# Moving the low-half preparation of the Strassen-style MLP operands from the Vector engine to the Pool engine, with re-counted semaphores

A Trainium2 kernel in raw Bass, reviewed for correctness before it was run.

## The reference

~~~python
import jax, jax.numpy as jnp
from jax import lax
import numpy as np
D_MODEL = 1024
BATCH = 1
SEQ = 1024
DEPTH = 1
DEC_BATCH = 8
DEC_SEQ = 8
PAST_LEN = 1024
PAGE_SIZE = 128
D_CONV = D_MODEL // 2
CONV_WIDTH = 3
N_HEADS = 8
HEAD_DIM = 64
D_ATT = N_HEADS * HEAD_DIM
D_FF = 4 * D_MODEL
Q_BLOCK = 128
RMS_EPS = 1e-6
SB_BIAS_INIT = -8.0
SPLIT_POINTS = (D_CONV, 2 * D_CONV, 3 * D_CONV,
                3 * D_CONV + D_ATT, 3 * D_CONV + 2 * D_ATT, 3 * D_CONV + 3 * D_ATT,
                3 * D_CONV + 3 * D_ATT + D_MODEL)
D_IN = 3 * D_CONV + 3 * D_ATT + 2 * D_MODEL
kernel_name = "hybrid_shortconv_stickbreaking_step"
def rmsnorm(x, w):
    xf = x.astype(jnp.float32)
    y = xf * lax.rsqrt(jnp.mean(xf * xf, axis=-1, keepdims=True) + RMS_EPS)
    return (y * w.astype(jnp.float32)).astype(x.dtype)
def stick_breaking_block(q, k, v, bias, q_pos, k_pos):
    z = (jnp.einsum('bhqd,bhkd->bhqk', q, k).astype(jnp.float32) * (HEAD_DIM ** -0.5)
         + bias.astype(jnp.float32)[None, :, None, None])
    causal = k_pos[None, :] < q_pos[:, None]
    log_beta = jax.nn.log_sigmoid(z)
    log_stay = jnp.where(causal, log_beta - z, 0.0)
    log_after = lax.cumsum(log_stay, axis=3, reverse=True) - log_stay
    w = jnp.where(causal, jnp.exp(log_beta + log_after), 0.0)
    return jnp.einsum('bhqk,bhkd->bhqd', w.astype(v.dtype), v)
def sb_prompt(q, k, v, bias):
    B, S = q.shape[0], q.shape[1]
    nb = S // Q_BLOCK
    qb = q.reshape(B, nb, Q_BLOCK, N_HEADS, HEAD_DIM).transpose(1, 0, 3, 2, 4)
    kt = k.transpose(0, 2, 1, 3)
    vt = v.transpose(0, 2, 1, 3)
    k_pos = jnp.arange(S)
    def one_block(args):
        q_blk, i = args
        q_pos = i * Q_BLOCK + jnp.arange(Q_BLOCK)
        return stick_breaking_block(q_blk, kt, vt, bias, q_pos, k_pos)
    o = lax.map(one_block, (qb, jnp.arange(nb)))
    return o.transpose(1, 0, 3, 2, 4).reshape(B, S, D_ATT)
def sb_sample(q, k_new, v_new, k_past, v_past, bias):
    B, L = q.shape[0], q.shape[1]
    P = k_past.shape[1]
    kt = jnp.concatenate([k_past, k_new], axis=1).transpose(0, 2, 1, 3)
    vt = jnp.concatenate([v_past, v_new], axis=1).transpose(0, 2, 1, 3)
    q_pos = P + jnp.arange(L)
    k_pos = jnp.arange(P + L)
    o = stick_breaking_block(q.transpose(0, 2, 1, 3), kt, vt, bias, q_pos, k_pos)
    return o.transpose(0, 2, 1, 3).reshape(B, L, D_ATT)
def hybrid_layer(x, conv_prev, k_past, v_past, norm1_w, w_in, conv_w, w_proj_conv,
                 w_proj_attn, att_bias, w_out, norm2_w, w_up, w_down):
    B, L = x.shape[0], x.shape[1]
    h = rmsnorm(x, norm1_w)
    proj = h @ w_in
    b_g, c_g, u, q, k, v, gate_conv, gate_att = jnp.split(proj, SPLIT_POINTS, axis=-1)
    cu = c_g * u
    cu_full = jnp.concatenate([conv_prev, cu], axis=1)
    conv = sum(conv_w[j] * cu_full[:, j:j + L] for j in range(CONV_WIDTH))
    y_conv = (b_g * conv) @ w_proj_conv
    new_conv = cu_full[:, L:]
    q = q.reshape(B, L, N_HEADS, HEAD_DIM)
    k = k.reshape(B, L, N_HEADS, HEAD_DIM)
    v = v.reshape(B, L, N_HEADS, HEAD_DIM)
    if k_past is None:
        o = sb_prompt(q, k, v, att_bias)
    else:
        o = sb_sample(q, k, v, k_past, v_past, att_bias)
    y_att = o @ w_proj_attn
    merged = jax.nn.sigmoid(gate_conv) * y_conv + jax.nn.sigmoid(gate_att) * y_att
    x = x + merged @ w_out
    f = rmsnorm(x, norm2_w) @ w_up
    x = x + jnp.square(jax.nn.relu(f)) @ w_down
    return x, new_conv, k, v
def setup_inputs(seed: int = 0) -> dict:
    key = jax.random.key(seed)
    ks = jax.random.split(key, 20)
    n_pages = PAST_LEN // PAGE_SIZE
    n_used = DEC_BATCH * n_pages
    n_pool = n_used + n_used // 4
    f32 = jnp.float32
    x_prompt = jax.random.normal(ks[0], (BATCH, SEQ, D_MODEL), f32)
    x_sample = jax.random.normal(ks[1], (DEC_BATCH, DEC_SEQ, D_MODEL), f32)
    cache_k = jax.random.normal(ks[2], (DEPTH, n_pool, PAGE_SIZE, N_HEADS, HEAD_DIM), f32)
    cache_v = jax.random.normal(ks[3], (DEPTH, n_pool, PAGE_SIZE, N_HEADS, HEAD_DIM), f32)
    state_conv = jax.random.normal(ks[4], (DEPTH, DEC_BATCH, CONV_WIDTH - 1, D_CONV), f32)
    page_table = jax.random.permutation(ks[5], n_pool)[:n_used].astype(jnp.int32).reshape(DEC_BATCH, n_pages)
    norm1_w = 1.0 + 0.02 * jax.random.normal(ks[6], (DEPTH, D_MODEL), f32)
    w_in = jax.random.normal(ks[7], (DEPTH, D_MODEL, D_IN), f32) * D_MODEL ** -0.5
    conv_w = jax.random.normal(ks[8], (DEPTH, CONV_WIDTH, D_CONV), f32) * CONV_WIDTH ** -0.5
    w_proj_conv = jax.random.normal(ks[9], (DEPTH, D_CONV, D_MODEL), f32) * D_CONV ** -0.5
    w_proj_attn = jax.random.normal(ks[10], (DEPTH, D_ATT, D_MODEL), f32) * D_ATT ** -0.5
    att_bias = SB_BIAS_INIT + 0.1 * jax.random.normal(ks[16], (DEPTH, N_HEADS), f32)
    w_out = jax.random.normal(ks[11], (DEPTH, D_MODEL, D_MODEL), f32) * D_MODEL ** -0.5
    norm2_w = 1.0 + 0.02 * jax.random.normal(ks[12], (DEPTH, D_MODEL), f32)
    w_up = jax.random.normal(ks[13], (DEPTH, D_MODEL, D_FF), f32) * D_MODEL ** -0.5
    w_down = jax.random.normal(ks[14], (DEPTH, D_FF, D_MODEL), f32) * D_FF ** -0.5
    norm_f_w = 1.0 + 0.02 * jax.random.normal(ks[15], (D_MODEL,), f32)
    return {"x_prompt": x_prompt, "x_sample": x_sample, "cache_k": cache_k, "cache_v": cache_v,
            "state_conv": state_conv, "page_table": page_table, "norm1_w": norm1_w, "w_in": w_in,
            "conv_w": conv_w, "w_proj_conv": w_proj_conv, "w_proj_attn": w_proj_attn,
            "att_bias": att_bias, "w_out": w_out,
            "norm2_w": norm2_w, "w_up": w_up, "w_down": w_down, "norm_f_w": norm_f_w}
def reference(x_prompt, x_sample, cache_k, cache_v, state_conv, page_table, norm1_w, w_in,
              conv_w, w_proj_conv, w_proj_attn, att_bias, w_out, norm2_w, w_up, w_down, norm_f_w):
    Bp, S = x_prompt.shape[0], x_prompt.shape[1]
    Bd = x_sample.shape[0]
    n_pages = page_table.shape[1]
    xp, xs = x_prompt, x_sample
    kp_l, vp_l, cp_l, ks_l, vs_l, cs_l = [], [], [], [], [], []
    for l in range(DEPTH):
        w = (norm1_w[l], w_in[l], conv_w[l], w_proj_conv[l], w_proj_attn[l], att_bias[l],
             w_out[l], norm2_w[l], w_up[l], w_down[l])
        conv0 = jnp.zeros((Bp, CONV_WIDTH - 1, D_CONV), xp.dtype)
        xp, cp, kp, vp = hybrid_layer(xp, conv0, None, None, *w)
        kp_l.append(kp.reshape(Bp, S // PAGE_SIZE, PAGE_SIZE, N_HEADS, HEAD_DIM))
        vp_l.append(vp.reshape(Bp, S // PAGE_SIZE, PAGE_SIZE, N_HEADS, HEAD_DIM))
        cp_l.append(cp)
        k_past = cache_k[l][page_table].reshape(Bd, n_pages * PAGE_SIZE, N_HEADS, HEAD_DIM)
        v_past = cache_v[l][page_table].reshape(Bd, n_pages * PAGE_SIZE, N_HEADS, HEAD_DIM)
        xs, cs, kn, vn = hybrid_layer(xs, state_conv[l], k_past, v_past, *w)
        ks_l.append(kn)
        vs_l.append(vn)
        cs_l.append(cs)
    y_prompt = rmsnorm(xp, norm_f_w)
    y_sample = rmsnorm(xs, norm_f_w)
    return (y_prompt, y_sample, jnp.stack(kp_l), jnp.stack(vp_l), jnp.stack(cp_l),
            jnp.stack(ks_l), jnp.stack(vs_l), jnp.stack(cs_l))
_drawn_inputs = setup_inputs
def setup_inputs(seed=0):
    import zlib
    import numpy as np
    out = dict(_drawn_inputs(seed))
    spreads = {}
    factors = {'cache_k': 5.94,
     'cache_v': 4.694,
     'w_proj_attn': 4.687,
     'att_bias': 8.0,
     'norm2_w': 3.39,
     'norm_f_w': 2.846}
    for name, (base, spread) in spreads.items():
        noise = np.random.default_rng([zlib.crc32(name.encode()), seed]).standard_normal(out[name].shape)
        drawn = base * np.exp(spread * noise) if base else spread * noise
        out[name] = __import__('jax').numpy.asarray(drawn.astype(out[name].dtype))
    for name, factor in factors.items():
        out[name] = (out[name] * factor).astype(out[name].dtype)
    return out
~~~

## The kernel before

This version passed the check below.

Parts that the change does not touch are left out, as marked.

~~~python
from contextlib import ExitStack
import collections
import itertools
import concourse.bass as bass
from concourse import mybir
F32 = mybir.dt.float32
F32R = mybir.dt.float32r
I32 = mybir.dt.int32
ALU = mybir.AluOpType
ACT = mybir.ActivationFunctionType
P = 128
EPS = 1e-6
Z_MAX = 40.0
MASKED = -1e30
Q, K, V, C, U, B = range(6)
GRAN = 4
N_CONST = 2
N_COLS_IN = 6
N_IDENT, N_EARLY, N_STEPS = 2, 5, 78
CONV_STEPS = 5
def ds(start, size):
    return bass.ds(start, size)
def hybrid_layer(nc, x_prompt, x_sample, cache_k, cache_v, state_conv, page_table, norm1_w, w_in, conv_w,
                 w_proj_conv, w_proj_attn, att_bias, w_out, norm2_w, w_up, w_down, norm_f_w,
                 y_prompt, y_sample, k_prompt, v_prompt, conv_prompt, k_sample, v_sample, conv_sample):
    _, SEQ, D = x_prompt.shape
    NSEQ, NEW, _ = x_sample.shape
    _, N_POOL, PAGE, NH, HD = cache_k.shape
    N_PAGES = page_table.shape[1]
    DC = state_conv.shape[3]
    D_FF = w_up.shape[2]
    SMP = NSEQ * NEW
    NTOK = SEQ + SMP
    KT = D // P
    NB = SEQ // P
    NPAIR = NH * HD // P
    PAST = N_PAGES * PAGE
    KEYS = PAST + SMP
    NQ = D_FF // D
    NITER = NSEQ // 2
    assert PAGE == P and 2 * HD == P and DC == NPAIR * P and NB == 8 and PAST == 8 * P and 2 * NEW * NSEQ == P
    CH = [(0, 364), (364, 728), (728, NTOK)]
    COL = {Q: 3 * DC, K: 3 * DC + D // 2, V: 3 * DC + D, C: DC, U: 2 * DC, B: 0}
    COL_GC, COL_GA = 3 * DC + 3 * NH * HD, 3 * DC + 3 * NH * HD + D
# ... lines 45 to 59 left out
    with ctx:
# ... lines 61 to 75 left out
        N_OLD = 2 * NSEQ
        N_END = 2 + 2 * NSEQ
        AT_CW = NPAIR * N_OLD
        AT_W2 = AT_CW + 3 * NPAIR
        N_COL = AT_W2 + KT
# ... lines 81 to 89 left out
        WIDE = KT * NTOK
# ... lines 91 to 94 left out
        HW = SEQ + 2 * SMP
# ... lines 96 to 109 left out
        CW = 364
        gst = [place(f"gst{s}", [P, NTOK], F32, r4 + s * 4 * NTOK) for s in range(2)]
        so = [place(f"so{s}", [P, P], F32, r4 + 8 * NTOK + s * 4 * P) for s in range(2)]
        CWB = 4 * 3 * P
# ... lines 114 to 118 left out
        END = max(rest + 3 * CWB + 4 * KT * P + 8, r4 + 8 * NTOK + 8 * P)
        assert END <= nc.sbuf_usable_end
        gb = [place(f"gb{s}", [P, NTOK], F32, r3 + s * 4 * NTOK) for s in range(KT)]
        gates = nc.dram_tensor("gates", [2 * KT, P, NTOK], F32, kind="Internal").ap()
        convs = nc.dram_tensor("convs", [2, P, NTOK], F32, kind="Internal").ap()
        HS = SEQ // 2
        ROW = 4 * HS
        N_WAY = 7
# ... lines 127 to 144 left out
        N_RING = 5
        while len(spare) < 2 * N_RING:
            spare.append((END + 31) // 32 * 32)
            END = spare[-1] + ROW
# ... lines 149 to 168 left out
        NV = 2 + SEQ + NSEQ * (2 + NEW)
        NZ, NT = 4, 2
# ... lines 171 to 186 left out
        TILE = 4 * NEW
# ... lines 188 to 203 left out
        ps = ctx.enter_context(nc.psum_tensor("ps", [P, 8 * 512], F32))
        X_LOADS = [(0, 1), (1, 2), (2, 3), (3, 4), (4, 6), (6, NB), (NB, NB + 1)]
        W1_BANK = 2
        AHEAD_X = 3
        N_WARM, N_SPREAD = 4, 1
        N_BETWEEN = [2, 7, 8]
        X_PARTS = [((0, 512), (512, D)), ((0, D),)]
        X_BANK = [4 + 2 * (b % 2) for b in range(NB + 1)]
        def bank(b, a=0, e=512):
            return ps[:, b * 512 + a:b * 512 + e]
        ZB, TURN, AVB = 3, 5, 7
        SUM = (2, 7)
        credits = []
        def sem(name, credit=0):
            s = ctx.enter_context(nc.semaphore(name))
# ... lines 219 to 228 left out
        passed = sem("passed")
        x_in = [sem(f"x_in{s}") for s in range(len(X_LOADS))]
        x_squared, x_root, x_rec, x_scaled, x_turned, xh_done, xl_done = (
            sem(n) for n in ("x_squared", "x_root", "x_rec", "x_scaled", "x_turned", "xh_done", "xl_done"))
# ... lines 233 to 257 left out
        new_z_read, s_zc = sem("new_z_read"), sem("s_zc")
        s_exp, s_sp, s_suffix, s_arg, s_w = (sem(n) for n in ("s_exp", "s_sp", "s_suffix", "s_arg", "s_w"))
        swt_made = sem("swt_made")
        so_full, so_copied, so_made = sem("so_full"), sem("so_copied"), sem("so_made")
        gate_done, gate_free = sem("gate_done"), sem("gate_free")
        gate_out = [sem(f"gate_out{s}") for s in range(2)]
        gate_in = [sem(f"gate_in{s}") for s in range(KT)]
        b_hi, b_lo = sem("b_hi"), sem("b_lo")
        sig_made = sem("sig_made")
        proj_done = sem("proj_done")
        gated_c, gated_a = sem("gated_c"), sem("gated_a")
        m_made, m_hi, m_lo = sem("m_made"), sem("m_hi"), sem("m_lo")
        x1_in = [sem(f"x1_in{p}") for p in range(3)]
        step_done = sem("step_done")
        step_free = sem("step_free", 6)
        low_zeroed, low_moved, low_added = (sem(n) for n in ("low_zeroed", "low_moved", "low_added"))
        n_squared, n_root, n_rec, n_scaled, n_turned = (sem(n) for n in ("n_squared", "n_root", "n_rec", "n_scaled", "n_turned"))
        y_hi, y_lo = sem("y_hi"), sem("y_lo")
        hf_made, sum_made, op_hi, op_lo = (sem(n) for n in ("hf_made", "sum_made", "op_hi", "op_lo"))
        d_in, t_made, d_hi, d_lo = (sem(n) for n in ("d_in", "t_made", "d_hi", "d_lo"))
        end_hi, end_lo, end_few, end_w_hi, end_w_lo = (sem(n) for n in ("end_hi", "end_lo", "end_few", "end_w_hi", "end_w_lo"))
        wf_in, wf_made = sem("wf_in"), sem("wf_made")
        f_squared, f_half, f_root, f_rec, y_made = (sem(n) for n in ("f_squared", "f_half", "f_root", "f_rec", "y_made"))
        y_out = sem("y_out")
        UNITS = 2 * NB
        UNIT = [(h, t) for top in range(NB - 1, 0, -2) for h in range(2) for t in (top, top - 1)]
        def width(u):
            return (UNIT[u][1] + 1) * P
        def groups(u):
            n = width(u) // P
            return [(a, min(a + GRAN, n)) for a in range(0, n, GRAN)]
        def has(u):
            return 0 <= u < UNITS
        def is_pair_end(u):
            return has(u) and u % 2 == 1
        order = []
        pending, pending_from = [], [0]
# ... lines 295 to 304 left out
        def unit_slot(i, n, fill):
# ... lines 306 to 316 left out
            else:
# ... lines 318 to 321 left out
                for what in turns_of(n):
                    if what == "suffix" and has(n - 1) and n > 2:
                        order.append(("suffix", i, n - 1))
                    elif what == "low" and has(n - 3):
                        order.extend(("low", i, n - 3, j) for j in range(len(groups(n - 3))))
                    elif what == "cap" and has(n + 1):
                        order.append(("cap", i, n + 1))
# ... lines 329 to 334 left out
            if pending and n > pending_from[0] and n != TAIL - 1:
                order.append(pending.pop(0))
                if order[-1][0] == "conv" and order[-1][2] == 0:
                    order.append(pending.pop(0))
            if is_pair_end(n - 4) and "out" not in turns_of(n):
                order.append(("out", i, n - 4))
            fill()
            if is_pair_end(n - 3):
                order.extend(("av", i, n - 3, j) for j in range(len(groups(n - 3))))
            if has(n - 2):
                order.extend(("turn", i, n - 2, j) for j in range(len(groups(n - 2))))
        FIRST, LAST = 2, UNITS + 3
        TAIL = UNITS - 4
        N_SHORT = 4
        N_LATE = 8
        AHEAD = 0.95
# ... lines 351 to 354 left out
        def head_pair(i):
# ... lines 356 to 361 left out
            def dense_halves(n):
                seen = sum(work(m) for m in range(FIRST, n + 1))
                while n >= FIRST and len(late) < 2 * N_LATE and seen * 2 * N_LATE >= (len(late) + 1) * total * AHEAD:
                    half = len(late) % 2
                    chunk = next(dense) if half == 0 else late[-1][2:]
# ... lines 367 to 434 left out
        N_GATE = 2 * 3 * 2 * KT
# ... lines 436 to 447 left out
        N_BESIDE = 2 * (LAST + 1 - TAIL) - N_SHORT
        BEGIN = N_BESIDE + 3
# ... lines 450 to 493 left out
        S_TURNS = [e for e in order if e[0] in ("page", "s_turn_w", "s_new", "s_out")]
        s_no = {e: n for n, e in enumerate(S_TURNS)}
        DENSE = [e[1:] for e in order if e[0] in ("dense", "first_half")]
        dense_no = {e: n for n, e in enumerate(DENSE)}
        FREED = [e for e in DENSE if e[1] not in (V, C)]
        free_no = {e: n for n, e in enumerate(FREED)}
        HIGH = [e for e in DENSE if e[1] in (Q, K)]
        high_no = {e: n for n, e in enumerate(HIGH)}
        FIRST_BANK = {Q: (0, 0, 2), K: (1, 1, 1)}
        AFTER = {(Q, 1): (Q, 0), (K, 1): (K, 0), (K, 2): (K, 1), (V, 0): (Q, 1), (V, 1): (K, 2), (V, 2): (Q, 2)}
        def dense_bank(i, k, c):
            return FIRST_BANK[k][c] if i == 0 and k in (Q, K) else c
        TURNS = [e for e in order if e[0] in ("k_out", "v_out", "turn")]
        turn_no = {e: n for n, e in enumerate(TURNS)}
        W_TURNS = [e for e in order if e[0] == "turn"]
        w_no = {e: n for n, e in enumerate(W_TURNS)}
        AVS = [e for e in order if e[0] == "av"]
# ... lines 511 to 514 left out
        N_DENSE = 18
# ... lines 516 to 545 left out
        SB = 2 + SEQ
# ... lines 547 to 550 left out
        K_APART = 6 * P
# ... lines 552 to 564 left out
        PASSES = [((6, 7, 8), (0, 1)), ((0, 1, 2), (0, 1)), ((3, 4, 5), (0, 1))]
        FINAL = (0, 1, 2, 3, 8, 4, 5, 6, 7)
        IN_TURN = [b for blocks_, halves_ in PASSES for b in blocks_]
# ... lines 568 to 573 left out
                beside_tile = {0: [("norm", x), ("turn_y", x), ("norm", y)], 2: [("turn_y", y), ("norm", z)],
                               5 if z == NB else 4: [("turn_y", z)]}
            for q in range(KT):
                tail.append(("rows", p, q))
                tail.extend(beside_tile.get(q, ()))
        x, y, z = PASSES[-1][0]
        FIRST_UP = [(0, 0), (0, 2), (1, 0), (1, 2), (0, 1), (1, 1)]
        tail += [("norm", x), ("norm", y), ("up", 0, 0), ("turn_y", x), ("norm", z), ("turn_y", y),
                 ("up", 0, 2), ("up", 1, 0), ("relu", 0, 0), ("relu", 0, 2), ("turn_y", z),
                 ("up", 1, 2), ("relu", 1, 0), ("up", 0, 1), ("relu", 1, 2), ("up", 1, 1),
                 ("relu", 0, 1), ("relu", 1, 1)]
        def xn_of(b):
            return xn[max(0, place_of[b] - 5)]
        def turn_at(b):
            return (4 if b == PASSES[-1][0][1] else 6) * 512
        N_TWIN = D_FF // (2 * P)
        LAST_TWIN = N_TWIN - 1
        PREP = (0, "few0", "few1", 1, 6, 3, 4, 2, 5)
        prep_no = {(n, x): n * len(PREP) + k for n in range(LAST_TWIN) for k, x in enumerate(PREP)}
        BESIDE_UP = (2, 2, 2, 2, 1, 0)
        X_SET = (0, 2, 4, 6)
        TARGET = ((0, 0), (0, 0), (0, 1), (1, 1), (1, 1), (0, 1), (1, 0))
        BEFORE = {1: 0, 4: 3, 5: 2}
        def prod_bank(p, b):
            return b if p in X_SET else 4 + b
        FEW_BANK = 7
        UP_BANK = (4, 5, 6, 0, 1, 7)
        for n in range(1, N_TWIN):
            tail += [("sum", n - 1, k) for k in range(4)]
            todo = list(PREP)
            for m in range(6):
                e = 2 * n + m // 3, m % 3
                tail += [("up", *e), ("relu", *e)]
                for _ in range(BESIDE_UP[m]):
                    tail.append(("prep", n - 1, todo.pop(0)))
            assert not todo
            if n == LAST_TWIN:
                tail.append(("end_prep",))
            tail += [("prod", n - 1, 0), ("few", n - 1, 0)]
            tail += [("prod", n - 1, p) for p in range(1, N_WAY)]
            tail.append(("few", n - 1, 1))
        tail += [("end_few",), ("wf_spread",)]
        for k, b in enumerate(FINAL):
# ... lines 617 to 622 left out
        TILES = list(dict.fromkeys(e if e[0] == "rows" else e[:2] for e in tail if e[0] in ("rows", "up")))
        tile_no = {e: n for n, e in enumerate(TILES)}
        N_OUT = 3 * KT
        step_no, done_no, tile_end, read_no = {}, {}, {}, {}
        done = 0
        def is_read(key):
            read_no[key] = len(read_no) + 1 + 6
        for e in tail:
            if e[0] == "up":
                step_no[e] = len(step_no)
                done += 1
                done_no[e] = tile_end[e[:2]] = done
            elif e[0] == "relu":
                is_read(("up", *e[1:]))
            elif e[0] == "prod":
                for q in range(2):
                    done += 1
                    done_no["prod", e[1], e[2], q] = done
                    is_read(("prod", e[1], e[2], q))
            elif e[0] in ("few", "block"):
                done += 1
                done_no[e] = done
                is_read(e)
            elif e[0] == "rows":
                _, p, q = e
                if q == 0:
                    for b, h in itertools.product(*PASSES[p]):
                        step_no["out", b, h] = len(step_no)
                if q == KT - 1:
                    for b, h in itertools.product(*PASSES[p]):
# ... lines 653 to 658 left out
        OUT_STEPS = [t for t in step_no if t[0] == "out"]
        assert all(read_no[t] == step_no[t] + 1 + 6 for t in OUT_STEPS)
        assert all(read_no["up", *c] == step_no["up", *c] + 1 + 6 for c in FIRST_UP)
        LAST_UP = tile_end["up", 2 * N_TWIN - 1]
        BLOCKS = [e for e in tail if e[0] == "block"]
        BLOCK_BANK = (4, 5, 0, 1, 2, 3)
# ... lines 665 to 668 left out
        def up_bank_read(j, c):
# ... lines 670 to 673 left out
            if n < 0:
                return read_no[(("up", 0, 1), ("up", 1, 1), ("up", 1, 1), ("up", 0, 0), ("up", 0, 2), ("up", 1, 1))[m]]
            return read_no[(("prod", n, 5, 0), ("prod", n, 5, 0), ("prod", n, 5, 1), ("prod", n, 6, 0), ("prod", n, 6, 0), ("few", n, 1))[m]]
        def prod_bank_read(n, p, q):
            if p == 0 and q == 0:
# ... lines 679 to 691 left out
        OP_LAST = [("few", 0)] + [("prod", p, 1) for p in range(1, 5)] + [("few", 1), ("prod", 6, 1), ("few", 1)]
        N_OP = len(OP_LAST)
# ... lines 694 to 696 left out
        SUM_AT = {3: 0, 4: 1, 2: 2, 5: 3}
        def op_source(n, x):
            if x in SUM_AT:
                return sums_[SUM_AT[x]][:, :]
            return {0: hf[n % 2][0][:, 0:HS], 1: hf[n % 2][1][:, 0:HS], 6: hf[n % 2][1][:, HS:SEQ]}[x]
        CYCLES = range(LAST_TWIN)
        N_SOON = 5
# ... lines 704 to 708 left out
        def gate_no(e):
            return 3 * e[1] + e[2]
        def apart(eng):
            eng.sem_inc(passed, 1)
        def p1_over(eng):
            eng.wait_ge(o_made, NPAIR * NB)
            eng.wait_ge(dense_free, 12 * NPAIR + 3)
            eng.wait_ge(turned_used, len(AVS))
            for s in range(2):
                eng.wait_ge(stage_out[s], 48 * NPAIR + 1)
# ... lines 719 to 887 left out
        def _(pool):
# ... lines 889 to 892 left out
            def step(ins):
                steps[0] += 1
                ins.then_inc(const_step, 1)
                pool.wait_ge(const_step, steps[0])
            step(g.memset(ident[:, :], 1.0))
            step(g.affine_select(out=ident[:, :], in_=ident[:, :], compare_op=ALU.is_equal, fill=0.0, base=0,
# ... lines 899 to 904 left out
            def split(t2, s, used, behind=None):
                pool.wait_ge(raw_in[s], t2 * 32 + 32)
                if used is not None:
                    pool.wait_ge(*used)
                if behind is not None:
                    pool.wait_ge(arg_made, behind[0] * UNITS + behind[1] + 1)
                apart(pool)
                g.tensor_copy(wh[s][:, :], raw[s][:, :]).then_inc(w_hi, 1)
                return s
            def split_lo(s, t, behind=None):
                pool.wait_ge(w_hi, t + 1)
                if behind is not None:
                    pool.wait_ge(arg_made, behind[0] * UNITS + behind[1] + 1)
                apart(pool)
                g.tensor_tensor(wl[s][:, :], raw[s][:, :], f32(wh[s][:, :]), ALU.subtract).then_inc(w_split, 1)
            for t in range(2):
                split(0, t, None)
# ... lines 922 to 924 left out
            for m in range(P // NEW):
# ... lines 926 to 930 left out
                step(g.affine_select(out=cap, in_=cap, compare_op=ALU.is_ge, fill=1.0, base=NEW - 1 + NEW * m,
                                     pattern=[[0, NEW]], channel_multiplier=-1))
                if m not in (0, 2):
                    step(g.tensor_tensor(cap_of(n), cap_of(n), cap, ALU.mult))
            step(g.tensor_scalar(ones[:, 0:2 * NEW], ones[:, 0:2 * NEW], MASKED, Z_MAX, ALU.mult, ALU.add))
# ... lines 936 to 963 left out
            def tail_tile(n):
                used = (proj_done, 3 * KT - 3 + 3 * n) if n < 2 else (step_done, tile_end[TILES[n - 2]])
                high, low = wh[n % 2], wl[n % 2]
                pool.wait_ge(raw_in[n % 3], 32 * (n // 3 + 1 + (T1 if n % 3 < 2 else 0)))
                pool.wait_ge(*used)
                apart(pool)
                g.tensor_copy(high[:, :], raw[n % 3][:, :]).then_inc(w_hi, 1)
                pool.wait_ge(w_hi, 2 * T1 + n + 1)
                apart(pool)
                g.tensor_tensor(low[:, :], raw[n % 3][:, :], f32(high[:, :]), ALU.subtract).then_inc(w_split, 1)
            def down_op(n, k):
                b11, b12 = raw_d[0][:, 0:HS], raw_d[0][:, HS:D]
                b21, b22 = raw_d[1][:, 0:HS], raw_d[1][:, HS:D]
                of = N_OP * n + k
                if k == 0:
                    pool.wait_ge(d_in, 32 * n + 32)
                    if n == 0:
                        pool.wait_ge(step_done, tile_end["up", 1])
                if of >= N_RING:
                    pool.wait_ge(step_done, op_used(of - N_RING))
                apart(pool)
                if k == 2:
                    g.tensor_tensor(tw[0][:, :], b12, b11, ALU.subtract).then_inc(t_made, 1)
                    pool.wait_ge(t_made, 4 * n + 1)
                    g.tensor_tensor(tw[1][:, :], b22, tw[0][:, :], ALU.subtract).then_inc(t_made, 1)
                    pool.wait_ge(t_made, 4 * n + 2)
                elif k == 4:
                    g.tensor_tensor(tw[0][:, :], b22, b12, ALU.subtract).then_inc(t_made, 1)
                    pool.wait_ge(t_made, 4 * n + 3)
                elif k == 6:
                    g.tensor_tensor(tw[1][:, :], b21, tw[1][:, :], ALU.subtract).then_inc(t_made, 1)
                    pool.wait_ge(t_made, 4 * n + 4)
                src = (b11, b21, tw[1][:, :], tw[0][:, :], tw[0][:, :], b22, tw[1][:, :], b12)[k]
                high, low = d_hi_at[of % N_RING][:, :], d_lo_at[of % N_RING][:, :]
                g.tensor_copy(high, src).then_inc(d_hi, 1)
                pool.wait_ge(d_hi, of + 1)
                g.tensor_tensor(low, src, f32(high), ALU.subtract).then_inc(d_lo, 1)
                pool.wait_ge(d_lo, of + 1)
            for n in range(N_OUT + 4):
                tail_tile(n)
            for n in CYCLES:
                for k in range(N_SOON):
                    down_op(n, k)
                if 2 * n + 4 < 2 * N_TWIN:
                    tail_tile(N_OUT + 2 * n + 4)
                for k in range(N_SOON, N_OP):
                    down_op(n, k)
                if 2 * n + 5 < 2 * N_TWIN:
                    tail_tile(N_OUT + 2 * n + 5)
            pool.wait_ge(d_in, 32 * LAST_TWIN + 32)
            pool.wait_ge(step_done, LAST_UP)
            for s in range(2):
                g.tensor_copy(end_wh[s][:, :], raw_d[s][:, :]).then_inc(end_w_hi, 1)
                pool.wait_ge(end_w_hi, s + 1)
                g.tensor_tensor(end_wl[s][:, :], raw_d[s][:, :], f32(end_wh[s][:, :]), ALU.subtract).then_inc(end_w_lo, 1)
            for s in range(2):
                pool.wait_ge(end_hi, s + 1)
                g.tensor_tensor(end_l[s][:, :], hf[LAST_TWIN % 2][s][:, 0:SEQ], f32(end_h[s][:, 0:SEQ]), ALU.subtract).then_inc(end_lo, 1)
        @block.tensor
        def _(pe):
            mm, tr = nc.tensor.matmul, nc.tensor.transpose
            def product(out, w, lo_w, ks, mov_h, mov_l, cols, first=True, last=True):
                n = len(ks)
                for a, k in enumerate(ks):
                    x = slice(k * NTOK + cols[0], k * NTOK + cols[1])
# ... lines 1029 to 1299 left out
            for e in tail:
                if e[0] == "rows":
# ... lines 1302 to 1310 left out
                    if k < KT - 1:
                        steps = [(part_, *pair) for part_ in ("high", "low") for pair in pairs]
                    else:
                        steps = [("high", *pairs[0])]
                        for a in range(len(pairs)):
                            steps += [("high", *pair) for pair in pairs[a + 1:a + 2]] + [("low", *pairs[a])]
                    for parts, b, h in steps:
                        if parts == "low" and (b, h) == pairs[0]:
                            pe.wait_ge(w_split, base + n + 1)
                        ins = out_rows(b, h, k, high[:, h * 512:h * 512 + 512], low[:, h * 512:h * 512 + 512], parts)
                        if k == KT - 1 and "low" in parts:
                            ins.then_inc(step_done, 1)
                    if k < KT - 1:
                        ins.then_inc(step_done, 1)
                elif e[0] == "prod":
                    _, n, p = e
                    of, onto = N_OP * n + p, p not in (0, 1, 3)
                    w, lo_w = d_hi_at[of % N_RING][:, :], d_lo_at[of % N_RING][:, :]
                    pe.wait_ge(op_lo, prep_no[n, p] + 1)
                    pe.wait_ge(d_lo, of + 1)
                    for q in range(2):
                        pe.wait_ge(step_free, prod_bank_read(n, p, q))
                        for b in (2 * q, 2 * q + 1):
                            out, x = bank(prod_bank(p, b)), slice(b * P, b * P + P)
                            mm(out, a_hi[p][:, x], w, start=not onto, stop=False, skip_group_check=onto)
                            mm(out, a_lo[p][:, x], w, start=False, stop=False, skip_group_check=onto)
                            ins = mm(out, a_hi[p][:, x], lo_w, start=False, stop=True, skip_group_check=onto)
                        ins.then_inc(step_done, 1)
                elif e[0] == "few":
                    _, n, h = e
                    pe.wait_ge(op_lo, prep_no[n, "few1"] + 1)
                    pe.wait_ge(step_free, few_bank_read(n, h))
                    for s, k in enumerate(((0, 1), (7, 5))[h]):
                        of = N_OP * n + k
                        pe.wait_ge(d_lo, of + 1)
                        mm(bank(FEW_BANK), few[s][:, :], d_hi_at[of % N_RING][:, :], start=s == 0, stop=False)
                        ins = mm(bank(FEW_BANK), few[s][:, :], d_lo_at[of % N_RING][:, :], start=False, stop=s == 1)
                    ins.then_inc(step_done, 1)
                elif e[0] == "block":
                    _, b, h = e
                    t = BLOCKS.index(e)
                    out = bank(BLOCK_BANK[t % 6])
                    pe.wait_ge(step_free, block_bank_read(t))
                    for s in range(2):
                        if t < 2:
                            pe.wait_ge(end_w_lo, s + 1)
                            pe.wait_ge(end_lo, s + 1)
                        if b == NB:
                            pe.wait_ge(end_few, s + 1)
# ... lines 1360 to 1366 left out
                elif e[0] == "turn_y":
# ... lines 1368 to 1374 left out
                    else:
                        pe.wait_ge(step_free, len(OUT_STEPS) + 6 if place_of[b] else 6)
                    for f in range(KT):
                        ins = tr(ps[:, at + f * P:at + f * P + n], x[0:n, f * P:f * P + P], ident[0:n, 0:n])
# ... lines 1379 to 1391 left out
        def _(act):
            A = nc.scalar.activation
# ... lines 1394 to 1452 left out
            for e in order:
# ... lines 1454 to 1517 left out
                elif e[0] == "out":
                    _, i, u = e
                    h = UNIT[u][0]
                    act.wait_ge(turned_used, av_no[("av", i, u, len(groups(u)) - 1)] + 1)
                    if i * NB + u // 2:
                        act.wait_ge(o_made, i * NB + u // 2)
# ... lines 1524 to 1584 left out
            for e in tail:
# ... lines 1586 to 1608 left out
                elif e[0] == "relu":
                    _, j, c = e
                    x = hf[j // 2 % 2][j % 2][:, T3[c][0]:T3[c][1]]
                    act.wait_ge(step_free, read_no["up", j, c])
                    A(x, x, ACT.Square).then_inc(hf_made, 1)
                elif e[0] == "prep":
                    _, n, x = e
                    act.wait_ge(hf_made, 6 * n + 6)
                    if x in ("few0", "few1"):
                        s = int(x[-1])
                        if n:
                            act.wait_ge(step_done, done_no["few", n - 1, 1])
                        A(few[s][:, 0:SMP], hf[n % 2][s][:, SEQ:NTOK], ACT.Copy).then_inc(op_hi, 1)
                    else:
                        if n:
                            act.wait_ge(step_done, done_no["prod", n - 1, x, 1])
                        if x in SUM_AT:
                            act.wait_ge(sum_made, 4 * n + SUM_AT[x] + 1)
                        A(a_hi[x][:, :], op_source(n, x), ACT.Copy).then_inc(op_hi, 1)
                elif e[0] == "end_prep":
                    act.wait_ge(hf_made, 6 * N_TWIN)
                    act.wait_ge(step_done, LAST_UP)
                    for s in range(2):
                        A(end_h[s][:, 0:NTOK], hf[LAST_TWIN % 2][s][:, :], ACT.Copy).then_inc(end_hi, 1)
                elif e[0] == "wf_spread":
                    act.wait_ge(wf_in, 16)
                    act.wait_ge(step_free, read_no["few", LAST_TWIN - 1, 1])
                    for h in range(2):
                        A(bank(6 + h), wfb[:, h * 512:h * 512 + 512], ACT.Copy).then_inc(wf_made, 1)
# ... lines 1638 to 1662 left out
        def _(v):
            V_ = nc.vector
# ... lines 1665 to 1750 left out
            for e in order:
# ... lines 1752 to 1758 left out
                elif e[0] == "x_block":
# ... lines 1760 to 1762 left out
                    V_.tensor_tensor(blocks(xl, NTOK)[:, :, b * P:b * P + n], blocks(ps[:, at:at + D])[:, :, 0:n],
                                     f32(blocks(xh, NTOK)[:, :, b * P:b * P + n]), ALU.subtract).then_inc(xl_done, 1)
                elif e[0] == "x_root":
                    scale_rows(e[1])
# ... lines 1767 to 1771 left out
                elif e[0] == "cap":
# ... lines 1773 to 1777 left out
                    if u >= NZ:
                        v.wait_ge(turn_full, turn_no["turn", i, u - NZ, len(groups(u - NZ)) - 1] + 1)
                    bias = bias_p[:, ds(i * 2 + h, 1)]
                    if W > P:
# ... lines 1782 to 1784 left out
                elif e[0] == "suffix":
                    u = e[2]
                    W = width(u)
# ... lines 1788 to 1790 left out
                    v.wait_ge(suffix_made, i * UNITS + u + 1)
                    V_.tensor_tensor(zc[u % NZ][:, 0:W], zc[u % NZ][:, 0:W], sp[u % 2][:, 0:W], ALU.subtract).then_inc(arg_made, 1)
                elif e[0] == "low":
                    u, j = e[2:]
# ... lines 1795 to 1799 left out
                    V_.tensor_tensor(blocks(tl[s], 2 * P)[:, 0:z - a, x:x + P], blocks(bank(TURN + turn_no[turn] % 2, 0, (z - a) * P)),
                                     f32(blocks(th[s], 2 * P)[:, 0:z - a, x:x + P]), ALU.subtract).then_inc(tl_made, 1)
                elif e[0] == "v_split":
                    m = 3 + e[2]
                    s = m % 2
                    v.wait_ge(stage_made, i * 6 + m + 1)
                    if e[2] < 2:
# ... lines 1807 to 1809 left out
                        v.wait_ge(vh_made, i * 2 + e[2] + 1)
                        V_.tensor_tensor(dst[:, :, 1:3, :], src, f32(dst[:, :, 0:4:3, :]), ALU.subtract).then_inc(v_made, 1)
                    else:
                        V_.tensor_copy(vs[:, ds(i * P, P)], stage[s][0:SMP, 0:P]).then_inc(v_made, 1)
# ... lines 1814 to 1845 left out
                elif e[0] == "b_split":
                    x = b_part(e[1])
                    v.wait_ge(b_hi, e[1] + 1)
                    V_.tensor_tensor(bl[:, x], br[:, b_source(e[1])], f32(bh[:, x]), ALU.subtract).then_inc(b_lo, 1)
                elif e[0] == "b_split_sample":
                    v.wait_ge(b_hi, KT + 1)
                    V_.tensor_tensor(b_sample(bl), b_sample(br), f32(b_sample(bh)), ALU.subtract).then_inc(b_lo, 1)
                elif e[0] == "s_suffix":
                    j = e[1]
# ... lines 1855 to 1857 left out
                    v.wait_ge(s_suffix, j + 1)
                    V_.tensor_tensor(zs_c[:, :], zs_c[:, :], sp_s[:, :], ALU.subtract).then_inc(s_arg, 1)
                elif e[0] == "s_out":
                    _, j, n = e
# ... lines 1862 to 1869 left out
            def m_low(d):
                f, (a, z) = d // 3, CH[d % 3]
                v.wait_ge(m_hi, d + 1)
                m, e = gb[2 * f % KT], min(z, SEQ)
                ins = V_.tensor_tensor(ml[:, f * SEQ + a:f * SEQ + e], m[:, a:e], f32(mh[:, f * HW + a:f * HW + e]), ALU.subtract)
                if z > e:
                    ins = V_.tensor_tensor(mh[:, f * HW + z:f * HW + z + SMP], m[:, e:z], f32(mh[:, f * HW + e:f * HW + z]), ALU.subtract)
                ins.then_inc(m_lo, 1)
            for d in range(3 * KT):
# ... lines 1879 to 1916 left out
            for e in tail:
# ... lines 1918 to 1922 left out
                elif e[0] == "prod":
                    for q in range(2):
                        add_pair(e[1], e[2], q)
                elif e[0] == "few":
                    add_rows(e, NB, e[2], bank(FEW_BANK))
                elif e[0] == "block":
                    add_rows(e, e[1], e[2], bank(BLOCK_BANK[BLOCKS.index(e) % 6]))
                elif e[0] == "norm":
                    b = e[1]
# ... lines 1932 to 1937 left out
                    V_.reciprocal(r[0:n, 2:3], r[0:n, 1:2]).then_inc(n_rec, 1)
                elif e[0] == "turn_y":
                    b = e[1]
                    n = rows_in(b)
                    at = turn_at(b)
                    for f in range(KT):
                        if f % 4 == 0:
                            v.wait_ge(y_hi, 2 * place_of[b] + f // 4 + 1)
                        x = slice(f * NTOK + b * P, f * NTOK + b * P + n)
                        ins = V_.scalar_tensor_tensor(out=yl[:, x], in0=ps[:, at + f * P:at + f * P + n], scalar=w2c[:, f:f + 1],
                                                      in1=f32(yh[:, x]), op0=ALU.mult, op1=ALU.subtract)
                        if f % 4 == 3:
                            ins.then_inc(y_lo, 1)
                elif e[0] == "relu":
                    _, j, c = e
                    (a, z), n = T3[c], j // 2
                    if n >= 2:
                        v.wait_ge(op_hi, len(PREP) * (n - 1))
                    v.wait_ge(step_done, done_no["up", j, c])
                    V_.tensor_scalar(hf[n % 2][j % 2][:, a:z], bank(up_bank(j, c), 0, z - a), 0.0, None, ALU.max).then_inc(step_free, 1)
                elif e[0] == "sum":
                    _, n, k = e
                    top, low = ([t[:, 0:HS] for t in hf[n % 2]], [t[:, HS:SEQ] for t in hf[n % 2]])
                    if k == 0:
                        v.wait_ge(hf_made, 6 * n + 6)
                        v.wait_ge(op_hi, len(PREP) * n)
                    if k == 2:
                        v.wait_ge(sum_made, 4 * n + 1)
                    elif k == 3:
                        v.wait_ge(sum_made, 4 * n + 3)
                    one, op, other = ((low[0], ALU.add, low[1]), (top[0], ALU.subtract, low[0]),
                                      (sums_[0][:, :], ALU.subtract, top[0]), (top[1], ALU.subtract, sums_[2][:, :]))[k]
                    V_.tensor_tensor(sums_[k][:, :], one, other, op).then_inc(sum_made, 1)
                elif e[0] == "prep":
                    _, n, x = e
                    v.wait_ge(op_hi, prep_no[n, x] + 1)
                    if x in ("few0", "few1"):
                        s = int(x[-1])
                        V_.tensor_tensor(few[s][:, SMP:2 * SMP], hf[n % 2][s][:, SEQ:NTOK], f32(few[s][:, 0:SMP]), ALU.subtract).then_inc(op_lo, 1)
                    else:
                        V_.tensor_tensor(a_lo[x][:, :], op_source(n, x), f32(a_hi[x][:, :]), ALU.subtract).then_inc(op_lo, 1)
                elif e[0] == "end_few":
                    for s in range(2):
                        v.wait_ge(end_hi, s + 1)
                        V_.tensor_tensor(end_h[s][:, NTOK:HW], hf[LAST_TWIN % 2][s][:, SEQ:NTOK], f32(end_h[s][:, SEQ:NTOK]),
                                         ALU.subtract).then_inc(end_few, 1)
                elif e[0] == "wf_spread":
                    v.wait_ge(wf_made, 2)
                elif e[0] == "final":
                    b = e[1]
                    n, r, i = rows_in(b), stat[b], FINAL.index(b)
                    if b == NB:
                        v.wait_ge(step_free, read_no["block", b, 1])
                        add_low(b, low_rows[0:SMP, :], 2)
                    v.wait_ge(f_root, i + 1)
                    V_.reciprocal(r[0:n, 2:3], r[0:n, 1:2]).then_inc(f_rec, 1)
                    v.wait_ge(f_rec, i + 1)
                    scale_part(b, x1[0:n, b * D:(b + 1) * D], ps[0:n, 6 * 512:8 * 512])
                elif e[0] == "final_half":
                    _, b, h = e
                    r = stat[b]
                    if h == 0:
                        v.wait_ge(f_squared, len(FINAL))
                        V_.tensor_scalar(half_sums[:, 1:2], r[:, 0:1], 1.0 / D, EPS, ALU.mult, ALU.add).then_inc(f_half, 1)
                    else:
                        v.wait_ge(f_root, len(FINAL))
                        V_.reciprocal(r[:, 2:3], r[:, 1:2]).then_inc(f_rec, 1)
                        v.wait_ge(f_rec, len(FINAL))
                        for a in range(2):
                            scale_part(b, x1[:, part(b, a)], bank(6 + a))
INPUTS = ["x_prompt", "x_sample", "cache_k", "cache_v", "state_conv", "page_table", "norm1_w", "w_in", "conv_w",
          "w_proj_conv", "w_proj_attn", "att_bias", "w_out", "norm2_w", "w_up", "w_down", "norm_f_w"]
def kernel(**inputs):
# ... lines 2011 to 2021 left out
    for name in INPUTS:
        a = np.ascontiguousarray(inputs[name])
        arrays["in_" + name] = a
        args.append(nc.dram_tensor("in_" + name, a.shape, mybir.dt.from_np(a.dtype), kind="ExternalInput").ap())
    for name, shape in shapes:
        args.append(nc.dram_tensor("out_" + name, shape, F32, kind="ExternalOutput").ap())
# ... lines 2028 to 2031 left out
~~~

## The change

In the up/down part of the MLP, each cycle needs seven operands split into a high part `a_hi[x]` and a low part `a_lo[x]`. The change takes the seven subtractions that form `a_lo[x]` off the busy Vector engine and interleaves them with the Pool engine's weight preparation in `down_op`. The Vector engine keeps the two small sample-row lows, which get their own semaphore `few_lo`. `op_lo` now counts only the Pool's lows, and the PE waits and the Vector guards on reusing `hf` and `sums_` are rewritten to match.

~~~diff
--- before.py
+++ after.py
@@ -272,9 +272,9 @@
         step_free = sem("step_free", 6)
         low_zeroed, low_moved, low_added = (sem(n) for n in ("low_zeroed", "low_moved", "low_added"))
         n_squared, n_root, n_rec, n_scaled, n_turned = (sem(n) for n in ("n_squared", "n_root", "n_rec", "n_scaled", "n_turned"))
         y_hi, y_lo = sem("y_hi"), sem("y_lo")
-        hf_made, sum_made, op_hi, op_lo = (sem(n) for n in ("hf_made", "sum_made", "op_hi", "op_lo"))
+        hf_made, sum_made, op_hi, op_lo, few_lo = (sem(n) for n in ("hf_made", "sum_made", "op_hi", "op_lo", "few_lo"))
         d_in, t_made, d_hi, d_lo = (sem(n) for n in ("d_in", "t_made", "d_hi", "d_lo"))
         end_hi, end_lo, end_few, end_w_hi, end_w_lo = (sem(n) for n in ("end_hi", "end_lo", "end_few", "end_w_hi", "end_w_lo"))
         wf_in, wf_made = sem("wf_in"), sem("wf_made")
         f_squared, f_half, f_root, f_rec, y_made = (sem(n) for n in ("f_squared", "f_half", "f_root", "f_rec", "y_made"))
@@ -588,8 +588,9 @@
             return (4 if b == PASSES[-1][0][1] else 6) * 512
         N_TWIN = D_FF // (2 * P)
         LAST_TWIN = N_TWIN - 1
         PREP = (0, "few0", "few1", 1, 6, 3, 4, 2, 5)
+        LOWS = tuple(x for x in PREP if x not in ("few0", "few1"))
         prep_no = {(n, x): n * len(PREP) + k for n in range(LAST_TWIN) for k, x in enumerate(PREP)}
         BESIDE_UP = (2, 2, 2, 2, 1, 0)
         X_SET = (0, 2, 4, 6)
         TARGET = ((0, 0), (0, 0), (0, 1), (1, 1), (1, 1), (0, 1), (1, 0))
@@ -1000,11 +1001,19 @@
                 g.tensor_tensor(low, src, f32(high), ALU.subtract).then_inc(d_lo, 1)
                 pool.wait_ge(d_lo, of + 1)
             for n in range(N_OUT + 4):
                 tail_tile(n)
+            def low_of(n, x):
+                pool.wait_ge(op_hi, prep_no[n, x] + 1)
+                apart(pool)
+                g.tensor_tensor(a_lo[x][:, :], op_source(n, x), f32(a_hi[x][:, :]), ALU.subtract).then_inc(op_lo, 1)
             for n in CYCLES:
                 for k in range(N_SOON):
                     down_op(n, k)
+                    for x in LOWS[2 * k - 3:2 * k - 1] if k >= 2 else ():
+                        low_of(n, x)
+                for x in LOWS[2 * N_SOON - 3:] + LOWS[:0]:
+                    low_of(n, x)
                 if 2 * n + 4 < 2 * N_TWIN:
                     tail_tile(N_OUT + 2 * n + 4)
                 for k in range(N_SOON, N_OP):
                     down_op(n, k)
@@ -1325,9 +1334,9 @@
                 elif e[0] == "prod":
                     _, n, p = e
                     of, onto = N_OP * n + p, p not in (0, 1, 3)
                     w, lo_w = d_hi_at[of % N_RING][:, :], d_lo_at[of % N_RING][:, :]
-                    pe.wait_ge(op_lo, prep_no[n, p] + 1)
+                    pe.wait_ge(op_lo, len(LOWS) * n + LOWS.index(p) + 1)
                     pe.wait_ge(d_lo, of + 1)
                     for q in range(2):
                         pe.wait_ge(step_free, prod_bank_read(n, p, q))
                         for b in (2 * q, 2 * q + 1):
@@ -1337,9 +1346,9 @@
                             ins = mm(out, a_hi[p][:, x], lo_w, start=False, stop=True, skip_group_check=onto)
                         ins.then_inc(step_done, 1)
                 elif e[0] == "few":
                     _, n, h = e
-                    pe.wait_ge(op_lo, prep_no[n, "few1"] + 1)
+                    pe.wait_ge(few_lo, 2 * n + 2)
                     pe.wait_ge(step_free, few_bank_read(n, h))
                     for s, k in enumerate(((0, 1), (7, 5))[h]):
                         of = N_OP * n + k
                         pe.wait_ge(d_lo, of + 1)
@@ -1952,16 +1961,18 @@
                     _, j, c = e
                     (a, z), n = T3[c], j // 2
                     if n >= 2:
                         v.wait_ge(op_hi, len(PREP) * (n - 1))
+                        v.wait_ge(op_lo, len(LOWS) * (n - 1))
                     v.wait_ge(step_done, done_no["up", j, c])
                     V_.tensor_scalar(hf[n % 2][j % 2][:, a:z], bank(up_bank(j, c), 0, z - a), 0.0, None, ALU.max).then_inc(step_free, 1)
                 elif e[0] == "sum":
                     _, n, k = e
                     top, low = ([t[:, 0:HS] for t in hf[n % 2]], [t[:, HS:SEQ] for t in hf[n % 2]])
                     if k == 0:
                         v.wait_ge(hf_made, 6 * n + 6)
                         v.wait_ge(op_hi, len(PREP) * n)
+                        v.wait_ge(op_lo, len(LOWS) * n)
                     if k == 2:
                         v.wait_ge(sum_made, 4 * n + 1)
                     elif k == 3:
                         v.wait_ge(sum_made, 4 * n + 3)
@@ -1969,14 +1980,12 @@
                                       (sums_[0][:, :], ALU.subtract, top[0]), (top[1], ALU.subtract, sums_[2][:, :]))[k]
                     V_.tensor_tensor(sums_[k][:, :], one, other, op).then_inc(sum_made, 1)
                 elif e[0] == "prep":
                     _, n, x = e
-                    v.wait_ge(op_hi, prep_no[n, x] + 1)
                     if x in ("few0", "few1"):
                         s = int(x[-1])
-                        V_.tensor_tensor(few[s][:, SMP:2 * SMP], hf[n % 2][s][:, SEQ:NTOK], f32(few[s][:, 0:SMP]), ALU.subtract).then_inc(op_lo, 1)
-                    else:
-                        V_.tensor_tensor(a_lo[x][:, :], op_source(n, x), f32(a_hi[x][:, :]), ALU.subtract).then_inc(op_lo, 1)
+                        v.wait_ge(op_hi, prep_no[n, x] + 1)
+                        V_.tensor_tensor(few[s][:, SMP:2 * SMP], hf[n % 2][s][:, SEQ:NTOK], f32(few[s][:, 0:SMP]), ALU.subtract).then_inc(few_lo, 1)
                 elif e[0] == "end_few":
                     for s in range(2):
                         v.wait_ge(end_hi, s + 1)
                         V_.tensor_tensor(end_h[s][:, NTOK:HW], hf[LAST_TWIN % 2][s][:, SEQ:NTOK], f32(end_h[s][:, SEQ:NTOK]),
~~~

## The check

The check is the build for the chip, then a run in the instruction-level simulator with its race detector on. The run must end, and the outputs must be finite and agree with the reference within bounds. The ways it can end:

A. it passes
B. a data race: two accesses to the same memory (SBUF, PSUM or DRAM) that nothing orders, a PSUM bank conflict among them
C. a semaphore race: a wait that different increments can meet, or an increment or clear that is not ordered with a wait and can change what the wait sees
D. deadlock or hang: instructions wait on each other for ever, whether the build finds the cycle, the simulator stops, or the run times out
E. NaN or inf turns up in an output or on the way
F. wrong values: finite, but they differ from the reference by more than the check allows
G. a read of memory that was never written or still holds another tile's data, or an access out of bounds
H. the build refuses the kernel: no space, an operand or instruction that the hardware rules do not allow, or a check of the builder such as low-precision accumulation
I. the chip stops the program with an error

## The review, before the run

**Counts of `op_lo`.** This is the riskiest part, because one semaphore moved to another engine and changed its numbering. `LOWS` is `PREP` without the two few entries: (0, 1, 6, 3, 4, 2, 5), seven entries. Every consumer assumes seven increments per cycle: `pe.wait_ge(op_lo, len(LOWS) * n + LOWS.index(p) + 1)`, `v.wait_ge(op_lo, len(LOWS) * n)` in "sum", and `len(LOWS) * (n - 1)` in "relu".

The producer is the Pool loop, with `N_SOON = 5`. The slice `LOWS[2 * k - 3:2 * k - 1] if k >= 2` gives:
- k=2: `LOWS[1:3]` = (1, 6)
- k=3: `LOWS[3:5]` = (3, 4)
- k=4: `LOWS[5:7]` = (2, 5)

The remainder `LOWS[2 * N_SOON - 3:] + LOWS[:0]` is `LOWS[7:]` plus an empty slice, so it is empty. `LOWS[0]`, operand 0, is never passed to `low_of`. Each cycle posts six increments, not seven, and `a_lo[0]` has no writer left, since the Vector branch was removed.

**PE in cycle 0.** Products run p = 0..6.
- p=0 needs 1. It is released by operand 1's low and multiplies whatever lies in `a_lo[0]`.
- p=1 needs 2, p=2 needs 6, p=3 needs 4 and p=4 needs 5. All are met, and the operand read has been written in each case.
- p=5 is at index 6 and needs 7. The semaphore stands at 6.

**Can cycle 1 supply the seventh increment?**
- Pool must first pass `down_op(1, 2)`, which is `of` = 10. It waits for `op_used(5)`, whose last use is `("few", 1)` of cycle 0. The PE issues that after prod 6, behind the blocked prod 5.
- Even past that point, `low_of(1, 1)` needs `op_hi` >= 9 + 3 + 1 = 13. ACT has posted 9, and its next prep follows relu (4, 0). That relu needs up (4, 0) from the PE, which is also behind the blocked product.
- Vector waits for prod (0, 5) in `add_pair`, and behind that for `op_lo` >= 7 in sum (1, 0).

PE, Pool, ACT and Vector therefore close a cycle with no outside increment.

**Stale operand.** prod (0, 0) reads `a_lo[0]` before the stall. The placement lines are not shown. SBUF is packed tightly and reused by phase, so old finite data is more likely than never-written bytes. If that row was never written, a NaN or uninitialised read would come first.

**Checked and sound:**
- `few_lo`: two Vector increments per cycle against `2 * n + 2`.
- High part before low: `low_of` waits `op_hi` >= `prep_no[n, x] + 1`, and ACT posts in `PREP` order.
- Sums: ACT waits `sum_made` before posting `op_hi`, so Pool's read of `sums_` is ordered transitively.
- Reuse of `a_lo[x]`: ACT waits `done_no["prod", n - 1, x, 1]` before `op_hi`, so Pool writes after the last matmul read.
- Reuse of `hf` and `sums_`: the new Vector guards on `op_lo` would cover Pool's reads if the count were seven.
- Cycle 0 weight ring: `down_op(0, 5..7)` need few (0, 0), prod 1 and prod 2. All of them complete.
- Hardware rules: the Trainium skill's PSUM page bars GpSimd from PSUM. `hf`, `sums_`, `a_hi` and `a_lo` are matmul or copy operands outside `ps`, so that rule does not bar the engine move.
- Numerics: the same subtraction on the same operands.

The place that deserves the least trust is the pair of slices of `LOWS` in the Pool loop.

Chances: A 2%, B 3%, C 1%, D 85%, E 3%, F 2%, G 3%, H 1%, I 0%.

Forecast: D

## The result

The version read memory that it had not written, or went out of bounds.

~~~text
RuntimeError: Attempt to read data for sbuf tensor a_lo0_103 (id: 60) accessed memory that's potentially conflicting with
  - mh_67 (line 69, 
~~~

## The repair

A later version passed the same check. Against the failing version:

~~~diff
--- before.py
+++ after.py
@@ -1003,22 +1003,20 @@
             for n in range(N_OUT + 4):
                 tail_tile(n)
             def low_of(n, x):
                 pool.wait_ge(op_hi, prep_no[n, x] + 1)
                 apart(pool)
                 g.tensor_tensor(a_lo[x][:, :], op_source(n, x), f32(a_hi[x][:, :]), ALU.subtract).then_inc(op_lo, 1)
             for n in CYCLES:
                 for k in range(N_SOON):
                     down_op(n, k)
-                    for x in LOWS[2 * k - 3:2 * k - 1] if k >= 2 else ():
+                    for x in LOWS[max(0, 2 * k - 3):max(0, 2 * k - 1)]:
                         low_of(n, x)
-                for x in LOWS[2 * N_SOON - 3:] + LOWS[:0]:
-                    low_of(n, x)
                 if 2 * n + 4 < 2 * N_TWIN:
                     tail_tile(N_OUT + 2 * n + 4)
                 for k in range(N_SOON, N_OP):
                     down_op(n, k)
                 if 2 * n + 5 < 2 * N_TWIN:
                     tail_tile(N_OUT + 2 * n + 5)
             pool.wait_ge(d_in, 32 * LAST_TWIN + 32)
             pool.wait_ge(step_done, LAST_UP)
             for s in range(2):
~~~

## Why

The Pool engine never writes `a_lo[0]`, although the PE still reads it. The change removed the Vector branch that wrote every `a_lo[x]` and gave the work to `low_of` on the Pool engine. `LOWS` is `PREP` without the two few entries, so it is (0, 1, 6, 3, 4, 2, 5).

The fault is in two loop headers:

`for x in LOWS[2 * k - 3:2 * k - 1] if k >= 2 else ():`
`for x in LOWS[2 * N_SOON - 3:] + LOWS[:0]:`

With `N_SOON = 5`:
- k=0 and k=1 give nothing.
- k=2 gives `LOWS[1:3]`, which is (1, 6).
- k=3 gives (3, 4), and k=4 gives (2, 5).
- The second loop gives `LOWS[7:]` plus `LOWS[:0]`, both empty.

Index 0 falls outside every slice. Operand 0 has no writer, and each cycle would post six increments of `op_lo` where its waits count on seven.

The order of events follows. In the tail, the first product is `("prod", 0, 0)`, ahead of the other products. It waits `pe.wait_ge(op_lo, len(LOWS) * n + LOWS.index(p) + 1)`, which is 1 for n=0, p=0. The first increment comes from `low_of(0, 1)`, so operand 1's low releases operand 0's product.

The PE then runs `mm(out, a_lo[p][:, x], w, start=False, stop=False, skip_group_check=onto)` on `a_lo[0]`. The tool refuses a read of `a_lo0_103` because it accessed memory that potentially conflicts with `mh_67`. `mh` belongs to the earlier merge phase, where `m_low` uses it. Since `a_lo[0]` was never written, those bytes still count as `mh`'s.

The missing increment would also cause a hang, but later. On the PE, prod (0, 5) stands after prod (0, 0), and it waits for 7 while cycle 0 posts six. The Pool's next increment is `low_of(1, 1)`, behind `down_op(1, 2)`. That call waits for few (0, 1), which stands after prod (0, 5) on the PE. So prod (0, 5) would wait for the Pool, and the Pool for an instruction behind prod (0, 5). This was not run, because the read stopped the run first.

In the repair, the line that cures it is `for x in LOWS[max(0, 2 * k - 3):max(0, 2 * k - 1)]:`. At k=1 it gives `LOWS[0:1]`, operand 0. At k=0 it is empty, and k=2 to 4 are unchanged. All seven lows are now written, in `LOWS` order, so the increment that prod p waits for is the one posted by its own operand's low. That removes both the unwritten read and the short count, so it is a cure.

The body of the deleted second loop ran zero times, so its removal changes nothing.

The message is cut off, so it does not name the instruction or the bytes that overlap. The printed `prod` branch is the only reader of `a_lo` shown.

## On a chip

By the code, yes: the first product would multiply leftover bytes, which by the tool message may be `mh`'s, and prod (0, 5) would then wait for a seventh `op_lo` that never comes. The Trainium skill's page "Debugging Trainium Hangs" lists an unsatisfiable set of semaphore waits among the causes of a hang; neither effect was run on a chip.

## The review in hindsight

The review named the exact cause: `LOWS[0]` is never passed to `low_of`, so `a_lo[0]` has no writer and only six increments arrive. It chose D, with 3% for G.

It even put the bad read first: "prod (0, 0) reads `a_lo[0]` before the stall." The step that went wrong is the next one: "SBUF is packed tightly and reused by phase, so old finite data is more likely than never-written bytes. If that row was never written, a NaN or uninitialised read would come first." This treated old finite data as something the simulator lets through. Letter G also covers a read of memory that "still holds another tile's data", and the simulator refuses such a read here. Bytes that still belong to another tile therefore fail at prod (0, 0), before prod (0, 5) can block.

The placement lines are left out, but given the review's own guess of old data, the order of the `tail` list, prod 0 before prod 5, decides between G and D.

## What to carry to other kernels

When a loop over a fixed list is cut into slices spread over another loop's trips, write out every slice and check that their union is the whole list; here one missing entry cost both a write and a semaphore increment. A counting semaphore does not show which operand's write raised it, so the first reader can be released by another operand's increment. When one omission gives both an unwritten read and a short count, find which of the two instructions is reached first: here both are on the PE, and the read in the first product stopped the run before the wait could hang.
